# A change to a kernel

A Trainium2 kernel in raw Bass. Each change is traced through the code before it is run; then its result is given, and at the end why.

## The inputs

From the reference program:

~~~python
D_MODEL = 2048
BATCH = 1
SEQ = 256
DEPTH = 1
MIX_WIDTH = D_MODEL
RWKV_WIDTH = MIX_WIDTH // 2
RWKV_HEAD = 64
RWKV_HEADS = RWKV_WIDTH // RWKV_HEAD
DECAY_LORA = 64
AAA_LORA = 64
GATE_LORA = 160
RWKV_LN_EPS = 64e-5
ATT_WIDTH = MIX_WIDTH - RWKV_WIDTH
ATT_HEAD = 128
ATT_HEADS = ATT_WIDTH // ATT_HEAD
ATT_KV_HEADS = 2
IDX_HEADS = 16
IDX_HEAD = 64
TOPK_MAX = 256
Q_BLOCK = 128
ROPE_THETA = 500000.0
N_MEM = 256
CROSS_HEADS = 4
CROSS_HEAD = 128
D_FF = 4 * D_MODEL
NORM_EPS = 1e-5
RWKV_SPLITS = (RWKV_WIDTH, RWKV_WIDTH, RWKV_WIDTH, DECAY_LORA, AAA_LORA, GATE_LORA)
ATT_SPLITS = (ATT_WIDTH, ATT_KV_HEADS * ATT_HEAD, ATT_KV_HEADS * ATT_HEAD,
              IDX_HEADS * IDX_HEAD, IDX_HEAD, IDX_HEADS)
RWKV_COLS = sum(RWKV_SPLITS)
ATT_COLS = sum(ATT_SPLITS)
IN_COLS = RWKV_COLS + ATT_COLS
GRID_W = 64
CTX_LEN = 256
N_MIXERS = 3
N_MOD = 6
EPS = 1e-6
NEG_INF = -1e30
D_FF_2 = 5632
FFN_CONV = 3
CHUNK = 128
A_WIDTH = 2 * D_MODEL
A_GROUPS = 16
NA_HEADS = 16
def setup_inputs(seed=0):
    out = dict(first_inputs(seed))
    for name, value in second_inputs(seed + 1).items():
        if name != "x":
            out[name + "_2"] = value
    return out
def setup_inputs(seed=0):
    import zlib
    import numpy as np
    out = dict(_drawn_inputs(seed))
    spreads = {}
    factors = {'a0': 3.11,
     'k_k': 3.615,
     'lnx_w': 5.928,
     'lnx_b': 6.297,
     'norm_cross': 8.0,
     'norm_mem': 8.0,
     'norm_mlp': 7.546,
     'ffn_conv_b_2': 5.219}
    for name, (base, spread) in spreads.items():
        noise = np.random.default_rng([zlib.crc32(name.encode()), seed]).standard_normal(out[name].shape)
        drawn = base * np.exp(spread * noise) if base else spread * noise
        out[name] = jnp.asarray(drawn.astype(out[name].dtype))
    for name, factor in factors.items():
        out[name] = (out[name] * factor).astype(out[name].dtype)
    return out
~~~

## The kernel

This version passes the check below. Parts that the changes do not touch are left out, as marked.

~~~python
from contextlib import ExitStack
import numpy as np
import concourse.bass as bass
from concourse import mybir
F32 = mybir.dt.float32
F32R = mybir.dt.float32r
I32 = mybir.dt.int32
U8 = mybir.dt.uint8
ALU = mybir.AluOpType
ACT = mybir.ActivationFunctionType
AX_X = mybir.AxisListType.X
P = 128
T = 256
D = 2048
DC = D // P
HEAD = 64
RW = 1024
RWT = RW // P
# ... lines 19 to 22 left out
RING = 4
SLOT = 1024
EPS_1 = 1e-5
# ... lines 26 to 51 left out
NT = 48
TW = T + 1
C_ID, C_ONES, C_BLK1, C_BLK64, C_ROPE, C_ROPEI, C_DUP, C_DUPR = range(8)
class Steps:
    def __init__(self, sems, names):
        self.sems, self.names, self.next = sems, names.split(), [0] * len(sems)
    def wait(self, eng, g, i, name):
        eng.wait_ge(self.sems[g], len(self.names) * i + self.names.index(name) + 1)
    def done(self, ins, g, name):
        assert self.names[self.next[g]] == name, (self.names[self.next[g]], name)
        self.next[g] = (self.next[g] + 1) % len(self.names)
        ins.then_inc(self.sems[g], 1)
def make_mixers(nc, at, sem, A, K, e):
    proj, par, col, one, ps, ident, act_in = (e[x] for x in "proj par col one ps ident act_in".split())
    apart = e["apart"]
    O1, O2, O3 = e["O_HI"], e["O_ACT"] + 16 * K, e["O_KV"]
# ... lines 68 to 119 left out
    RD = steps("rwkv_d", "r0 r k0 k v0 v kr kq ld cs cp km kv kk am k2 bp bo at rt b0 bt kt tb l0 l1 l2 l3 m0 x0 xt0 "
                         "m1 m2 xt1 x1 m3 xt2 x2 m4 xt3 x3 m5 xt4 x4 xt5 zw r2 mt1 mt2 n0 n1 n2 s2a s2b s3a s3b "
                         "ya yb yc yq ve vi yn yw yo yg lo")
    RA = steps("rwkv_a", "sg aa gg e1 e2 e3 root ta c1 c2 c3 c4 c5 za ac y1 vr hi")
# ... lines 124 to 141 left out
    def sync(sp):
# ... lines 143 to 147 left out
        for g in lanes:
            sp.wait_ge(RD.sems[g], RWKV_ALL)
# ... lines 150 to 153 left out
    def gpsimd(pool):
        k = [0]
        def link(ins):
            ins.then_inc(tab_p, 1)
            k[0] += 1
            pool.wait_ge(tab_p, k[0])
# ... lines 160 to 164 left out
        pool.wait_ge(e["evac_done"], e["p_done"])
# ... lines 166 to 168 left out
        link(pool.tensor_copy(tp[:, 2, :], posi[:, :]))
        ang, rnd = tp[:, 0, :], tp[:, 1, :]
        for q in range(4):
            link(pool.tensor_scalar(ang, tp[:, 2, :], col("inv_freq", q // 2), None, ALU.mult))
            cosine = q % 2 == 0
            link(pool.tensor_scalar(rnd, ang, 1 / two_pi, 0.25 if cosine else 0.0, ALU.mult, ALU.add))
            link(pool.tensor_scalar(rnd, rnd, magic, None, ALU.add))
            link(pool.tensor_scalar(rnd, rnd, -magic, None, ALU.add))
            for c in (c1, c2, c3):
                link(pool.tensor_scalar(tab[:, q, :], rnd, -c, None, ALU.mult))
                link(pool.tensor_tensor(ang, ang, tab[:, q, :], ALU.add))
            link(pool.tensor_scalar(ang, ang, np.pi / 2 if cosine else 0.0, 3.1415925, ALU.add, ALU.min))
            link(pool.tensor_scalar(tab[:, q, :], ang, -3.1415925, None, ALU.max))
        for g in lanes:
            ID.wait(pool, g, 3, "a3")
        for b, (src, pre) in enumerate(((sc, "c"), (bias, "d"))):
            if b:
                JD.wait(pool, 0, 0, "bi")
            for tb in range(2):
                v = src[:, 0:P] if tb == 0 else src[:, P:384]
                JP.done(pool.affine_select(out=v, in_=v, pattern=[[-1, P * (tb + 1)]], compare_op=ALU.is_ge,
                                           fill=-1e30, base=P * tb, channel_multiplier=1), 0, f"{pre}{tb}")
    def scalar(act):
# ... lines 192 to 194 left out
        with act.Fori(0, 4) as i:
            for g in lanes:
                n = 2 * i + g
                RT.wait(act, g, i, "lora")
                RA.done(act.activation(lda[g][:, 0, :], ps[:, 4 * g, 0:T], ACT.Sigmoid, bias=col("w0", n)), g, "sg")
                RA.done(act.activation(lda[g][:, 1, :], ps[:, 4 * g, T:2 * T], ACT.Sigmoid, bias=col("a0", n)), g, "aa")
                RA.done(act.activation(gg[g][:, :], ps[:, 4 * g + 1, 0:T], ACT.Copy), g, "gg")
            for g in lanes:
                RD.wait(act, g, i, "cp")
                RA.done(act.activation(dec[g][:, 0, :], cs[g][:, :], ACT.Exp), g, "e1")
                RA.done(act.activation(dec[g][:, 1, :], cs[g][:, :], ACT.Exp, scale=-1.0), g, "e2")
                RA.done(act.activation(dec[g][:, 2, :], lda[g][:, 0, :], ACT.Exp), g, "e3")
            for g in lanes:
                RD.wait(act, g, i, "km")
                RA.done(act.activation(rn[g][:, :], rn[g][:, :], ACT.Sqrt), g, "root")
# ... lines 210 to 232 left out
            for g in lanes:
                RD.wait(act, g, i, "yg")
                apart(act)
# ... lines 236 to 244 left out
        with act.Fori(0, 2) as i:
            for k in range(6):
# ... lines 247 to 252 left out
                if 1 <= k <= 4:
# ... lines 254 to 258 left out
                    apart(act)
                    HA.done(act.activation(one(act_in[:, bass.ds(8 + 4 * i + q, 1), 0:T]), ps[:, 4 * (q % 2) + 3, 0:T],
                                           ACT.Copy), 0, f"h{q}")
    def shifted(dve, dst, tile, mu, first, second):
        if isinstance(tile, int):
# ... lines 264 to 266 left out
        first(dve.tensor_tensor(dst, before, now, ALU.subtract))
        second(dve.scalar_tensor_tensor(dst, dst, mu, now, ALU.mult, ALU.add))
    def vector(dve):
        c_half = float(np.exp(-0.5))
        dve.wait_ge(mk_in, 32)
        dve.wait_ge(e["evac_done"], e["p_done"])
        k = [0]
        def link(ins):
            ins.then_inc(pre_d, 1)
            k[0] += 1
            dve.wait_ge(pre_d, k[0])
        for q in range(3):
            shifted(dve, lx[:, q, :], T_LORA + q, col("mu", 24 + q), link, link)
        link(dve.tensor_scalar(omka, col("k_a", 0, RWT), -1.0, 1.0, ALU.mult, ALU.add))
        with dve.Fori(0, 4) as i:
# ... lines 282 to 285 left out
            for g in lanes:
                for q, x in enumerate("rkv"):
                    shifted(dve, rkv[g][:, q, :], 8 * q + 2 * i + g, col("mu", 8 * q + 2 * i + g),
                            lambda ins: do(g, x + "0", ins), lambda ins: do(g, x, ins))
            for g in lanes:
                do(g, "kr", dve.tensor_scalar(kk[g][:, :], rkv[g][:, 1, :], col("k_k", 2 * i + g), None, ALU.mult))
# ... lines 292 to 301 left out
            for g in lanes:
                n = 2 * i + g
                t = lambda q: tmp[g][:, q, :]
                RA.wait(dve, g, i, "root")
                do(g, "kv", dve.reciprocal(rn[g][:, :], rn[g][:, :]))
                do(g, "kk", dve.tensor_tensor(kk[g][:, :], kk[g][:, :], rn[g][:, :], ALU.mult))
                do(g, "am", dve.tensor_scalar(t(0), lda[g][:, 1, :], col("k_a", n), par[:, bass.ds(COL["spare"] + 16 + n, 1)],
                                              ALU.mult, ALU.add))
                do(g, "k2", dve.tensor_tensor(t(1), rkv[g][:, 1, :], t(0), ALU.mult))
                do(g, "bp", dve.scalar_tensor_tensor(t(2), rkv[g][:, 0, :], col("r_k", n), t(1), ALU.mult, ALU.mult))
# ... lines 312 to 316 left out
                do(g, "at", dve.scalar_tensor_tensor(ar[g][:, 0, :], kk[g][:, :], -1.0, dec[g][:, 2, :], ALU.mult, ALU.mult),
                   False)
# ... lines 319 to 390 left out
            for g in lanes:
# ... lines 392 to 394 left out
                do(g, "vi", dve.reciprocal(rn[g][:, :], rn[g][:, :]))
                do(g, "yn", dve.tensor_tensor(y, y, rn[g][:, :], ALU.mult))
                do(g, "yw", dve.tensor_scalar(y, y, col("lnx_w", n), col("lnx_b", n), ALU.mult, ALU.add))
# ... lines 398 to 453 left out
        with dve.Fori(0, 2) as i:
# ... lines 455 to 468 left out
            for k in range(6):
# ... lines 470 to 481 left out
                if 1 <= k <= 4:
                    q = k - 1
                    HA.wait(dve, 0, i, f"eb{q}")
                    hd_(f"rc{q}", dve.reciprocal(sx_[:, q, 2:4], sx_[:, q, 2:4]), True)
# ... lines 486 to 493 left out
    def tensor(pe):
        pe.wait_ge(pre_a, 2)
        pe.wait_ge(mk_in, 32)
        with pe.Fori(0, 4) as i:
# ... lines 498 to 513 left out
            for g in lanes:
                RD.wait(pe, g, i, "kt")
                for q, src in enumerate((ar[g][:, 0, :], bk[g][:, 0, :], bk[g][:, 1, :], rkv[g][:, 2, :])):
                    for c in range(2):
                        at_ = (2 * (q % 2) + c) * P
                        ins = pe.transpose(ps[:, 4 * g + 2 + q // 2, at_:at_ + P], src[:, c * P:(c + 1) * P], ident[:, :])
# ... lines 520 to 579 left out
            for c in (1, 2):
                for g in lanes:
# ... lines 582 to 584 left out
                    apart(pe)
# ... lines 586 to 590 left out
            for g in lanes:
                RD.wait(pe, g, i, "s3b")
                apart(pe)
# ... lines 594 to 606 left out
        for g in lanes:
            pe.wait_ge(RD.sems[g], RWKV_ALL)
# ... lines 609 to 631 left out
        with pe.Fori(0, 2) as i:
# ... lines 633 to 642 left out
            for k in range(5):
# ... lines 644 to 651 left out
                if k >= 1:
# ... lines 653 to 657 left out
                    HT.done(ins, 0, f"pt{q}")
                    HA.wait(pe, 0, i, f"pc{q}")
                    o = ps[:, 4 * (q % 2) + 3, :]
                    pe.matmul(o[:, 0:P], vs[:, 0, :], pt[q % 2][:, 0, :], start=True, stop=True)
                    pe.matmul(o[:, P:T], vs[:, 0, :], pt[q % 2][:, 1, :], start=True, stop=False)
# ... lines 663 to 677 stand in the diff
            if p < S:
# ... lines 679 to 686 stand in the diff
        if iters > 1:
            with eng.Fori(0, iters - 1) as i:
                body(i, False)
        body(iters - 1, True)
    return loop
# ... lines 692 to 700 left out
class Lin:
    def __init__(self, n0, g0, lens, iters):
        self.n0, self.g0, self.lens, self.iters, self.S = n0, g0, lens, iters, sum(lens)
        self.ends = [sum(lens[:k + 1]) for k in range(len(lens))]
        assert n0 % RING == 0 and self.S % RING == 0 and (iters == 1 or len(lens) % 2 == 0)
    def slot(self, i, p):
        return self.n0 + i * self.S + p
    def group(self, i, g):
        return self.g0 + i * len(self.lens) + g
    def tile(self, i, g, t):
        return 4 * self.group(i, g) + t
    def bank(self, g, t):
        return 4 * ((self.g0 + g) % 2) + t
def build(nc, A, out):
# ... lines 715 to 717 left out
    def sems(names):
        return [sem(x) for x in names.split()]
# ... lines 720 to 722 left out
    K = 1024
    def at(name, shape, off, dt=F32, end=None):
        size = 4
        for d in shape[1:]:
            size *= d
        assert off + size <= (room if end is None else end), (name, off, size)
        return nc.alloc_sbuf_tensor_at(name, shape, dt, offset=base + off)
    O_RAW, O_HI, O_LO, O_XN, O_ACT, O_P = 16 * K, 32 * K, 48 * K, 64 * K, 96 * K, 128 * K
    O_KV = O_P + (NT * TW * 4 + 31) // 32 * 32
    O_ADA = O_KV + 8 * K
    O_PAR = O_ADA + 8 * K
    O_TMP = O_PAR + (NPAR * 4 + 31) // 32 * 32
    h = at("h", [P, DC, T], 0)
    raw = at("raw", [P, RING, SLOT], O_RAW)
    whi = at("whi", [P, RING, SLOT], O_HI, F32R)
    wlo = at("wlo", [P, RING, SLOT], O_LO, F32R)
    xn = at("xn", [P, DC, 2 * T], O_XN, F32R)
    act_in = at("act_in", [P, DC, 2 * T], O_ACT, F32R)
    proj = at("proj", [P, NT, TW], O_P)
    kv = at("kv", [P, 8, T], O_KV)
    adaw = at("adaw", [P, 2, SLOT], O_ADA)
    par = at("par", [P, NPAR], O_PAR)
    hl = at("hl", [P, 4, T], O_TMP)
# ... lines 746 to 752 stand in the diff
    silu_c = at("silu_c", [P, DC], O_TMP + 11 * K + 512)
    zero = at("zero", [P, 1], O_TMP + 11 * K + 576)
    ada = at("ada", [P, 24, 512], O_P)
    memx = at("memx", [P, DC, T], O_P + 32 * K)
    qx = at("qx", [P, 4, T], O_P + 32 * K)
    vx = at("vx", [P, 4, 2, P], O_P + 36 * K)
# ... lines 759 to 764 stand in the diff
    wst = at("wst", [P, 16, P], O_P + 40 * K, end=O_KV)
    bsb = at("bsb", [P, 16, P], O_KV)
    zc = at("zc", [P, 4, T + 2], O_P)
    yc = at("yc", [P, 4, T], O_P + 8 * K)
    fin = at("fin", [P, DC, T], O_P + 16 * K)
    ps = ctx.enter_context(nc.psum_tensor("ps", [P, 8, 512], F32))
    def col(name, j=0, n=1):
        c = COL[name] + j
        return par[:, bass.ds(c, n)] if not isinstance(c, int) else par[:, c:c + n]
    def one(x):
        return x.rearrange("p a c -> p (a c)")
    L, n, g = {}, 0, 0
    for name, it, lens in [("w_in", 6, [8, 8]), ("mix_out", 1, [8] * 4), ("kv", 1, [8, 8]), ("q", 1, [8]),
                           ("o", 1, [2] * 4), ("mlp", 4, [8] * 8), ("a_v", 4, [8, 8]), ("a_uo", 2, [8] * 8),
                           ("ffn", 2, [8] * 12), ("ffn_tail", 1, [8] * 6 + [6] * 4)]:
        L[name] = Lin(n, g, lens, it)
# ... lines 781 to 786 stand in the diff
    hi_done, lo_done, slot_used, tile_done, hl_done, evac_done = sems(
        "hi_done lo_done slot_used tile_done hl_done evac_done")
    ada_sum, ada_red, mod_done = sems("ada_sum ada_red mod_done")
# ... lines 790 to 796 stand in the diff
    m_t, m_a, m_d = sems("m_t m_a m_d")
# ... lines 798 to 812 stand in the diff
    mixer = make_mixers(nc, at, sem, A, K, dict(O_HI=O_HI, O_ACT=O_ACT, O_KV=O_KV, proj=proj, par=par,
                                                col=col, one=one, ps=ps, ident=ident, act_in=act_in,
                                                evac_done=evac_done, apart=apart, par_in=par_in,
                                                O_HL=O_TMP,
                                                p_done=8 + 4 * 12))
    stat_bank = {nm: L[ph].bank(0, 0) for nm, ph in [("mix", "w_in"), ("mem", "mix_out"), ("cross", "q"),
                                                     ("mlp", "mlp"), ("final", "a_v"), ("g0", "a_v"), ("av", "a_uo"),
                                                     ("g1", "ffn")]}
    stat_bank["out"] = L["ffn_tail"].bank(10, 0)
    norm_after = {"mem": L["mix_out"].g0, "cross": L["q"].g0, "mlp": L["mlp"].g0, "final": L["a_v"].g0,
                  "g0": L["a_v"].g0, "av": L["a_uo"].g0, "g1": L["ffn"].g0, "out": L["ffn_tail"].g0 + 10}
    ada_bank = stat_bank["final"] + 1
    FT = {"ffn": 0, "ffn_tail": 64}
    FC = {"ffn": 0, "ffn_tail": 32}
    def tile_wait(eng, lin, i, g, t):
        if t < 3:
            eng.wait_ge(tile_done, 3 * lin.group(i, g) + t + 1)
        else:
            eng.wait_ge(slot_used, lin.slot(i, lin.ends[g]) + RING)
# ... lines 832 to 852 left out
    def cross_vector(dve):
        XT.wait(dve, 0, 0, "vt1")
        XD.done(dve.tensor_copy(vx[:, 2:4, :, :], ps[:, 7, :].rearrange("p (a b c) -> p a b c", a=2, b=2)), 0, "v1")
        for k in range(6):
# ... lines 857 to 866 left out
            if 1 <= k <= 4:
                q = k - 1
                XA.wait(dve, 0, 0, f"e{q}1")
                XD.done(dve.reciprocal(stx[:, q, 2:4], stx[:, q, 2:4]), 0, f"rc{q}")
# ... lines 871 to 879 left out
    def cross_tensor(pe):
        for b in range(2):
            for hh in range(2):
                for m in range(2):
                    ins = pe.transpose(ps[:, 4 * b + 3, (2 * hh + m) * P:(2 * hh + m + 1) * P],
                                       kv[:, 4 + 2 * b + hh, m * P:(m + 1) * P], ident[:, :])
            XT.done(ins, 0, f"vt{b}")
        def scores(k):
            if k >= 2:
                XD.wait(pe, 0, 0, f"sm{k - 2}")
            for b in range(2):
                ins = pe.matmul(ps[:, 4 * (k % 2), b * T:(b + 1) * T], qx[:, k, b * P:(b + 1) * P], kv[:, k, :],
# ... lines 892 to 914 left out
    MT = Steps(sems("mix_t0 mix_t1"), "turn mix")
    MA = Steps(sems("mix_a0 mix_a1"), "turned")
    MD = Steps(sems("mix_d0 mix_d1"), "scaled s0 s1")
# ... lines 918 to 923 left out
    def mixing_vector(dve):
        with dve.Fori(0, 8) as i:
            for r in range(2):
                MD.done(dve.tensor_tensor(vstat[:, r, :, :], vmix[:, bass.ds(4 * i + 2 * r, 2), :],
                                          rstd[:, :].unsqueeze(1).to_broadcast([P, 2, T]), ALU.mult), r, "scaled")
            for r in range(2):
                MT.wait(dve, r, i, "mix")
                for q in range(2):
                    MD.done(dve.scalar_tensor_tensor(
                        vmix[:, bass.ds(4 * i + 2 * r + q, 1), :].rearrange("p a (n t) -> p (a n) t", n=2),
                        ps[:, 4 * r + 1, q * T:(q + 1) * T].rearrange("p (n t) -> p n t", n=2),
                        col("g_v", 4 * i + 2 * r + q),
                        bsb[:, bass.ds(2 * i + r, 1), :].to_broadcast([P, 2, P]), ALU.mult, ALU.add), r, f"s{q}")
    def mixing_tensor(pe):
        with pe.Fori(0, 8) as i:
# ... lines 939 to 945 left out
            for r in range(2):
# ... lines 947 to 950 left out
                MT.done(ins, r, "mix")
    block = ctx.enter_context(nc.Block())
    @block.sync
    def _(sp):
# ... lines 955 to 964 left out
        def stream(n0, n1, ada0=0, per=0):
            with sp.Fori(0, (n1 - n0) // 4) as q:
                for r in range(4):
                    load(n0 + 4 * q + r, r)
# ... lines 969 to 971 left out
        first = L["mix_out"].n0
        stream(0, first)
        for r in range(RING):
            load(first + r, r)
# ... lines 976 to 979 left out
        for nm, nxt in [("mix_out", "kv"), ("kv", "q"), ("q", "o"), ("o", "mlp"), ("mlp", "a_v")]:
            if nm == "mix_out":
                stream(first + 4, L[nxt].n0, 4, 4)
            else:
                stream(L[nm].n0, L[nxt].n0, *ADA_AT[nm])
        stream(L["a_v"].n0, NSLOT)
        for q in range(4):
            sp.wait_ge(fin_done, 4 * q + 4)
            sp.dma_start(out[:, 4 * q:4 * q + 4, :], fin[:, 4 * q:4 * q + 4, :]).then_inc(out_in, 16)
        sp.wait_ge(out_in, 64)
    @block.gpsimd
# ... lines 991 to 1022 stand in the diff
        act.dma_start(ident[:, :], A["const"][:, C_ID, :]).then_inc(const_in, 16)
        act.dma_start(ones[:, :], A["const"][:, C_ONES, :]).then_inc(const_in, 16)
        mixer["loads"](act)
        loop = looped(act)
        def split(lin):
            def f(i, p):
                r = p % RING
                act.wait_ge(w_landed[r], 16 * (lin.n0 // 4 + i * (lin.S // 4) + p // 4 + 1))
                act.wait_ge(slot_used, lin.slot(i, p) + 1)
                act.activation(whi[:, r, :], raw[:, r, :], ACT.Copy).then_inc(hi_done, 1)
            return f
        def half(lin, i, g, t):
            tile_wait(act, lin, i, g, t)
            act.wait_ge(evac_done, lin.tile(i, g, t) + 5)
            act.activation(hl[:, t, :], ps[:, lin.bank(g, t), T:2 * T], ACT.Copy).then_inc(hl_done, 1)
        def squares(src, n0):
            for j in range(DC):
                if n0 + j >= 4:
                    act.wait_ge(ss_done, n0 + j - 3)
                act.activation(tt[:, j % 4, :], src[:, j, :], ACT.Square).then_inc(sq_done, 1)
        def norm(nm):
            act.wait_ge(rt_done, NORM[nm] + 1)
            act.activation(root, half_x, ACT.Sqrt, scale=-2.0).then_inc(rs_done, 1)
        def prepare(nm, shift=None):
            for j in range(DC):
                act.wait_ge(xp_done, XP[nm] + j + 1)
                b = zero[:, :] if shift is None else mod[:, shift + j:shift + j + 1]
                act.activation(xn[:, j, 0:T], tt[:, j % 4, :], ACT.Identity, bias=b).then_inc(xh_done, 1)
# ... lines 1051 to 1059 stand in the diff
            act.wait_ge(r_done, AI[nm] + 16 * i + m + 1)
# ... lines 1061 to 1067 stand in the diff
        act.wait_ge(cols_zero, 2)
        act.activation(silu_c[:, :], col("c", 0, DC), ACT.Silu).then_inc(silu_done, 1)
        norm("mix")
        prepare("mix")
        run("w_in", half)
# ... lines 1073 to 1076 left out
        squares(memx, SQ["mem"][0])
        norm("mem")
        prepare("mem")
        run("mix_out", lambda lin, i, g, t: staged(t, lambda t: half(lin, i, g, t), residual("mix_out", i, 0)(g)))
        run("kv", half)
        norm("cross")
        prepare("cross")
# ... lines 1084 to 1086 left out
        norm("mlp")
        prepare("mlp")
        def mlp(lin, i, g, t):
            if g < 4:
                staged(t, lambda t: half(lin, i, g, t), lambda t: high("mlp", i, 4 * g + t))
            else:
# ... lines 1093 to 1102 stand in the diff
        act.dma_start(bsb[:, :, :], A["bsb"]).then_inc(mix_in, 16)
        prepare("g0", 0)
        def a_v(lin, i, g, t):
            def gelu(t):
                m = 8 * i + 4 * g + t
                act.wait_ge(evac_done, lin.tile(i, g, t) + 9)
                apart(act)
                act.activation(one(vmix[:, bass.ds(m, 1), :]), tt[:, t, :], ACT.Gelu_apprx_tanh).then_inc(v_done, 1)
                act.wait_ge(v_done, m + 1)
                apart(act)
                act.activation(tt[:, t, :], one(vmix[:, bass.ds(m, 1), :]), ACT.Square).then_inc(sq_done, 1)
            staged(t, lambda t: half(lin, i, g, t), gelu)
        run("a_v", a_v)
        norm("av")
        mixing_scalar(act)
        def a_uo(lin, i, g, t):
            def gelu(t):
                act.wait_ge(evac_done, lin.tile(i, g, t) + 9)
                act.activation(tt[:, t, :], tt[:, t, :], ACT.Gelu_apprx_tanh).then_inc(g_done, 1)
            if g < 4:
                staged(t, lambda t: half(lin, i, g, t), gelu, lambda t: high("a_uo", i, 4 * g + t))
            else:
                staged(t, lambda t: half(lin, i, g, t), residual("a_uo", i, 4)(g))
        run("a_uo", a_uo)
        norm("g1")
        prepare("g1", 48)
        def ffn(nm, up):
            def f(lin, i, g, t):
                if g >= up:
                    return staged(t, lambda t: half(lin, i, g, t), residual(nm, i, up)(g))
                k4 = FT[nm] + 4 * (len(lin.lens) - 4) * i + 4 * g
                def middle(t):
                    act.wait_ge(evac_done, lin.tile(i, g, t) + 9)
                    apart(act)
                    a = FC[nm] + 16 * i + 2 * g + t % 2
                    c = COL["conv"] + 8 * a + 4 * (t // 2)
                    w = lambda q: par[:, c + q:c + q + 1] if isinstance(c, int) else par[:, bass.ds(c + q, 1)]
                    act.activation(yc[:, t, :], zc[:, t, 1:T + 1], ACT.Identity, bias=w(3), scale=w(1))\
# ... lines 1141 to 1150 left out
        run("ffn", ffn("ffn", 8))
        run("ffn_tail", ffn("ffn_tail", 6))
        norm("out")
    @block.vector
    def _(dve):
        dve.sem_inc(lo_done, RING)
        dve.sem_inc(evac_done, 8)
        dve.sem_inc(ada_sum, 3)
        loop = looped(dve)
        def split(lin, ada_at=None):
            def f(i, p):
                r = p % RING
                n = lin.slot(i, p)
                dve.wait_ge(hi_done, n + 1)
                dve.tensor_tensor(wlo[:, r, :], raw[:, r, :], whi[:, r, :].bitcast(F32), ALU.subtract)\
                   .then_inc(lo_done, 1)
                if ada_at and (ada_at[1] == 4 or p % 2):
                    sum_ada(lin, i, *ada_at, p if ada_at[1] == 4 else p // 2)
            return f
        def sum_ada(lin, i, a0, per, m):
            more = lin.S * per // 4
# ... lines 1172 to 1174 left out
            for c in range(2):
                dst = ada[:, a, :] if isinstance(a, int) else one(ada[:, bass.ds(a, 1), :])
# ... lines 1177 to 1181 left out
                    dve.wait_ge(ada_sum, 2 * n + c + 3)
                    ins = dve.scalar_tensor_tensor(dst, w, s, dst, ALU.mult, ALU.add)
                ins.then_inc(ada_sum, 1)
        def add(lin, i, g, t, dst):
# ... lines 1186 to 1206 stand in the diff
                s = zero[:, :] if shift is None else mod[:, shift + j:shift + j + 1]
# ... lines 1208 to 1214 stand in the diff
            low(DC - 1)
        def residual(nm, i, down, gate=None):
# ... lines 1217 to 1223 stand in the diff
                        ins = dve.tensor_tensor(h[:, m, :], h[:, m, :], tt[:, t, :], ALU.add)
                    else:
                        ins = dve.scalar_tensor_tensor(h[:, m, :], tt[:, t, :], mod[:, gate + m:gate + m + 1],
                                                       h[:, m, :], ALU.mult, ALU.add)
                    ins.then_inc(h_sum, 1)
                return q
            return f
        def low(nm, i, m):
            dve.wait_ge(ah_done, AI[nm] + 16 * i + m + 1)
            dve.tensor_tensor(act_in[:, m, T:2 * T], tt[:, m % 4, :], act_in[:, m, 0:T].bitcast(F32), ALU.subtract)\
# ... lines 1234 to 1240 stand in the diff
        prepare("mix", h, lambda j: col("norm_mix", j))
        dve.wait_ge(silu_done, 1)
        dve.wait_ge(cols_zero, 2)
        run("w_in", lambda lin, i, g, t: add(lin, i, g, t, one(proj[:, bass.ds(8 * i + 4 * g + t, 1), 1:TW])
                                             if not isinstance(i, int) else proj[:, 8 * i + 4 * g + t, 1:TW]))
        mixer["vector"](dve)
        dve.wait_ge(mem_in, 16)
        norm("mem", EPS_1)
        prepare("mem", memx, lambda j: col("norm_mem", j))
        run("mix_out", lambda lin, i, g, t: residual("mix_out", i, 0)(g)(t), ADA_AT["mix_out"])
        run("kv", lambda lin, i, g, t: add(lin, i, g, t, kv[:, 4 * g + t, :]), ADA_AT["kv"])
        norm("cross", EPS_1)
        prepare("cross", h, lambda j: col("norm_cross", j))
        run("q", lambda lin, i, g, t: add(lin, i, g, t, qx[:, t, :]), ADA_AT["q"])
        dve.wait_ge(evac_done, 8 + 4 * L["o"].g0)
        cross_vector(dve)
        run("o", lambda lin, i, g, t: residual("o", i, 0)(g)(t), ADA_AT["o"])
        norm("mlp", EPS_1)
        prepare("mlp", h, lambda j: col("norm_mlp", j))
# ... lines 1260 to 1266 stand in the diff
                   .then_inc(r_done, 1)
            if g < 4:
                staged(t, up, lambda t: low("mlp", i, 4 * g + t))
# ... lines 1270 to 1279 stand in the diff
        for q, nm in ((16, "norm_g0"), (64, "norm_g1")):
# ... lines 1281 to 1286 stand in the diff
        def a_v(lin, i, g, t):
            dve.wait_ge(ss_done, SQ["av"][0] + 8 * i + 4 * g + t - 3)
            add(lin, i, g, t, tt[:, t, :])
        run("a_v", a_v)
        norm("av", EPS_2, 4096)
        dve.wait_ge(v_done, 32)
        dve.wait_ge(mix_in, 32)
        mixing_vector(dve)
        for r in range(2):
# ... lines 1296 to 1302 stand in the diff
                dve.wait_ge(g_done, 16 * i + m + 1)
                v = vmix[:, 16 * i + m, :] if isinstance(i, int) else one(vmix[:, bass.ds(16 * i + m, 1), :])
                dve.tensor_tensor(tt[:, t, :], tt[:, t, :], v, ALU.mult).then_inc(r_done, 1)
            if g < 4:
                staged(t, u, times_s, lambda t: low("a_uo", i, 4 * g + t))
            else:
                residual("a_uo", i, 4, 32)(g)(t)
        run("a_uo", a_uo)
        norm("g1", EPS_2)
        prepare("g1", h, lambda j: mod[:, 96 + DC + j:97 + DC + j], 48)
# ... lines 1313 to 1315 left out
        def ffn(nm, up):
            def f(lin, i, g, t):
                if g >= up:
                    return residual(nm, i, up, 80)(g)(t)
                k4 = FT[nm] + 4 * (len(lin.lens) - 4) * i + 4 * g
                def z(t):
                    add(lin, i, g, t, zc[:, t, 1:T + 1])
                def taps(t):
                    a = FC[nm] + 16 * i + 2 * g + t % 2
                    c = COL["conv"] + 8 * a + 4 * (t // 2)
                    w = lambda q: par[:, c + q:c + q + 1] if isinstance(c, int) else par[:, bass.ds(c + q, 1)]
                    dve.wait_ge(y_done, k4 + t + 1)
                    dve.scalar_tensor_tensor(yc[:, t, :], zc[:, t, 0:T], w(0), yc[:, t, :], ALU.mult, ALU.add)\
                       .then_inc(y_sum, 1)
                    dve.wait_ge(y_sum, 2 * (k4 + t) + 1)
                    dve.scalar_tensor_tensor(yc[:, t, :], zc[:, t, 2:T + 2], w(2), yc[:, t, :], ALU.mult, ALU.add)\
                       .then_inc(y_sum, 1)
# ... lines 1333 to 1339 stand in the diff
                def lo(t):
                    if t >= 2:
                        low(nm, i, 2 * g + t - 2)
                staged(t, z, taps, product, lo)
            return f
        run("ffn", ffn("ffn", 8))
        run("ffn_tail", ffn("ffn_tail", 6))
        norm("out", EPS_2)
        for j in range(DC):
            dve.scalar_tensor_tensor(fin[:, j, :], h[:, j, :], col("final_g", j), rstd[:, :], ALU.mult, ALU.mult)\
               .then_inc(fin_done, 1)
    @block.tensor
    def _(pe):
        pe.sem_inc(slot_used, RING)
        def group(lin, i, g, x, ready):
            p0 = lin.ends[g] - lin.lens[g]
            for s in range(lin.lens[g]):
                r = (p0 + s) % RING
                pe.wait_ge(lo_done, lin.slot(i, p0 + s) + 1 + RING)
                for c in range(2):
                    kc = 2 * s + c
                    first, last = kc == 0, kc == 2 * lin.lens[g] - 1
                    if ready:
                        pe.wait_ge(ready[0], ready[1] + kc + 1)
                    for t in range(4):
                        if first:
                            pe.wait_ge(evac_done, lin.tile(i, g, t) + 1)
                        b = lin.bank(g, t)
                        w = slice(c * 512 + t * P, c * 512 + (t + 1) * P)
                        if not last:
                            pe.matmul(ps[:, b, :], whi[:, r, w], x[:, kc, :], start=first, stop=False)
# ... lines 1371 to 1376 left out
        def run(nm, x, ready):
            lin = L[nm]
            def body(i, _):
                for g in range(len(lin.lens)):
                    xx, rd = (x(g), ready(i, g)) if callable(x) else (x, ready)
                    group(lin, i, g, xx, rd)
            if lin.iters > 1:
                with pe.Fori(0, lin.iters) as i:
                    body(i, False)
            else:
                body(0, True)
        def stat(nm, after=None):
            b = stat_bank[nm]
            pe.wait_ge(ss_done, SQ[nm][1])
            if after is not None:
                pe.wait_ge(evac_done, 4 * after + 1)
            pe.matmul(ps[:, b, 0:T], ones[:, :], ss[:, :], start=True, stop=True).then_inc(stat_done, 1)
        pe.wait_ge(const_in, 32)
        stat("mix")
        run("w_in", xn, (xn_ready, XP["mix"]))
        mixer["tensor"](pe)
        pe.wait_ge(mixer["lo"], mixer["lo_all"])
        stat("mem")
        run("mix_out", act_in, None)
        run("kv", xn, (xn_ready, XP["mem"]))
        stat("cross", L["q"].g0)
        run("q", xn, (xn_ready, XP["cross"]))
        pe.wait_ge(evac_done, 8 + 4 * L["o"].g0)
        cross_tensor(pe)
        XD.wait(pe, 0, 0, "lo3")
        run("o", act_in, None)
# ... lines 1408 to 1423 stand in the diff
        pe.wait_ge(evac_done, 8 + 4 * L["a_uo"].g0)
        mixing_tensor(pe)
        for r in range(2):
            MD.wait(pe, r, 7, "s1")
        run("a_uo", lambda g: xn if g < 4 else act_in,
            lambda i, g: {4: (ai_ready, AI["a_uo"] + 16 * i)}.get(g))
        stat("g1", L["ffn"].g0)
        run("ffn", lambda g: xn if g < 8 else act_in,
            lambda i, g: {0: (xn_ready, XP["g1"]), 8: (ai_ready, AI["ffn"] + 16 * i)}.get(g))
        run("ffn_tail", lambda g: xn if g < 6 else act_in,
            lambda i, g: {6: (ai_ready, AI["ffn_tail"])}.get(g))
        stat("out", L["ffn_tail"].g0 + 10)
# ... lines 1436 to 1438 left out
def _slots(w, groups):
    rows = w.shape[0]
    outs = []
    for cols in groups:
        parts = [w[:, a:b] if b > a else np.zeros((rows, a - b), w.dtype) for a, b in cols]
        g = np.concatenate(parts, 1) if len(parts) > 1 else parts[0]
        assert g.shape[1] == 512, g.shape
        outs.append(g.reshape(rows // 256, 2, P, 512).transpose(0, 2, 1, 3).reshape(rows // 256, P, SLOT))
# ... lines 1447 to 1450 left out
def _arrays(x):
# ... lines 1452 to 1463 left out
    up, down = f["w_up"][0], f["w_down"][0]
    for q in range(4):
        s += _plain(up, D * q, D)
        s += _plain(down, r0=D * q, r1=D * q + D)
# ... lines 1468 to 1486 left out
    put("norm_final", _chunks(f["norm_final"]))
# ... lines 1488 to 1497 left out
    for q, (width, half) in enumerate(((128, 16), (64, 8))):
        inv = (np.float32(THETA) ** (-np.arange(half, dtype=np.float32) / np.float32(half))).astype(np.float32)
        p = np.arange(P) % width
# ... lines 1501 to 1526 left out
    tiles = lambda w: w.reshape(w.shape[0], RWT, P).transpose(1, 0, 2)
    lora[:, 0:64, 0] = tiles(f["w_decay_up"][0])
    lora[:, 64:128, 1] = tiles(f["a_up"][0])
    lora[:, :, 2] = tiles(f["g_up"][0][0:128])
    lora[:, 0:32, 3] = tiles(f["g_up"][0][128:160])
    feat = lambda v: np.ascontiguousarray(v.T.reshape(DC, P, T).transpose(1, 0, 2))
    return {
        "xT": feat(f["x"][0]), "memT": feat(f["mem"][0]), "pos": f["positions"].astype(np.int32), "stream": stream,
# ... lines 1535 to 1538 left out
def kernel(**inputs):
# ... lines 1540 to 1545 left out
    out = nc.dram_tensor("out", (P, DC, T), F32, kind="ExternalOutput").ap()
# ... lines 1547 to 1550 left out
~~~

## The check

Each version is built for the chip and then run in the instruction-level simulator with its race detector on. The run must end, and the outputs must be finite and agree with the reference within bounds. A version can fail by a data race, a semaphore race, a deadlock, NaN or inf, wrong values, a read of memory that it has not written, or a refusal by the build. The simulator fills memory that was never written with NaN and refuses most reads of bytes that still belong to an earlier tile. The race detector takes semaphore waits and drains, with what follows from them, as order. Queue order serves between TensorE's matmuls and transposes, except in the row-tile case below; on another engine it does not order a compute instruction's write after an earlier compute instruction's read, whatever the distance. It also counts as data races, when nothing orders them, two engines on one PSUM bank and 32-partition quadrant, reads included; two matmuls from different row tiles of one tiling mode into one bank and quadrant; and two Pool instructions in which different Q7 cores both read or both write the same 16 partitions, the cores being counted from each operand's start partition. A wait on an engine's compute instruction covers its earlier compute instructions. Most reads of SBUF or PSUM bytes last written under another tensor's name are refused, padding included.

## Change 1, to the kernel above

~~~diff
--- before.py
+++ after.py
@@ -663,15 +663,15 @@
                     HT.done(pe.matmul(o[:, P:T], vs[:, 1, :], pt[q % 2][:, 2, :], start=False, stop=True), 0, f"o{q}")
     return dict(sync=sync, gpsimd=gpsimd, scalar=scalar, vector=vector, tensor=tensor, loads=loads,
                 lo=HD.sems[0], lo_all=2 * len(HD.names))
-def schedule(loop, iters, lens, split, evac):
-    S = sum(lens)
+def schedule(loop, iters, lens, split, evac, primed=False, ahead=None, aside=None):
+    S, R = sum(lens), RING + 1
     due, end = {}, 0
     for g, ln in enumerate(lens):
         end += ln
         for t in range(4):
-            due.setdefault(end + 1 + (t * ln) // 8, []).append((g, t))
-    R = max(due) - S + 1
-    for p in range(R):
+            due.setdefault(max(R, end + 1 + (t * ln) // 8), []).append((g, t))
+    assert max(due) < S + R
+    for p in range(RING if primed else 0, R):
         split(0, p)
     def body(i, last):
         for p in range(R, S + R):
@@ -679,8 +679,12 @@
                 split(i, p)
             elif not last:
                 split(i + 1, p - S)
+            elif ahead and p - S < RING:
+                ahead(0, p - S)
             for g, t in due.get(p, ()):
                 evac(i, g, t)
+            if aside:
+                aside(p)
     loop(iters, body)
 def looped(eng):
     def loop(iters, body):
@@ -746,7 +750,7 @@
     tt = at("tt", [P, 4, T], O_TMP + 4 * K)
     ss = at("ss", [P, T], O_TMP + 8 * K)
     rstd = at("rstd", [P, T], O_TMP + 9 * K)
-    half_x, root = hl[:, 0, :], hl[:, 1, :]
+    half_x, root, rstd2 = hl[:, 0, :], hl[:, 1, :], hl[:, 2, :]
     ident = at("ident", [P, P], O_TMP + 10 * K)
     ones = at("ones", [P, P], O_TMP + 10 * K + 512)
     mod = at("mod", [P, 96 + 2 * DC], O_TMP + 11 * K)
@@ -759,6 +763,8 @@
     sx = at("sx", [P, 2, 2, T], O_P + 40 * K)
     pxt = at("pxt", [P, 2, 4, P], O_P + 44 * K)
     stx = at("stx", [P, 4, 4], O_PAR + 4 * (COL["spare"]))
+    tg = at("tg", [P, 4, T], O_KV)
+    sg = at("sg", [P, T], O_KV + 4 * K)
     vmix = at("vmix", [P, AWC, T], O_P)
     vstat = at("vstat", [P, 2, 2, T], O_P + 32 * K)
     vtok = at("vtok", [P, 2, 4, P], O_P + 36 * K)
@@ -781,6 +787,8 @@
         n += it * sum(lens)
         g += it * len(lens)
     NSLOT = n
+    AHEAD = {"mix_out": "kv", "kv": "q", "q": "o", "o": "mlp", "mlp": "a_v", "a_v": "a_uo", "a_uo": "ffn",
+             "ffn": "ffn_tail"}
     ADA_AT = {"mix_out": (0, 4), "kv": (32, 4), "q": (48, 4), "o": (56, 4), "mlp": (64, 2)}
     w_landed = [sem(f"w_landed{r}") for r in range(RING)]
     ada_landed = [sem(f"ada_landed{r}") for r in range(2)]
@@ -790,7 +798,7 @@
     par_in, h_in, const_in, mem_in, mix_in, out_in = sems("par_in h_in const_in mem_in mix_in out_in")
     sq_done, ss_done, stat_done, rt_done, rs_done, rstd_done = sems(
         "sq_done ss_done stat_done rt_done rs_done rstd_done")
-    xp_done, xh_done, xn_ready = sems("xp_done xh_done xn_ready")
+    rs2_done, xp_done, xh_done, xn_ready = sems("rs2_done xp_done xh_done xn_ready")
     h_sum, r_done, ah_done, ai_ready, g_done, v_done = sems("h_sum r_done ah_done ai_ready g_done v_done")
     cols_zero, silu_done, h_normed, fin_done = sems("cols_zero silu_done h_normed fin_done")
     x_t, x_a, x_d = sems("x_t x_a x_d")
@@ -798,15 +806,17 @@
     y_done, y_sum, s_done, pads = sems("y_done y_sum s_done pads")
     NORM = {nm: k for k, nm in enumerate(["mix", "mem", "cross", "mlp", "final", "g0", "av", "g1", "out"])}
     SQ, k = {}, 0
-    for nm, c in [("mix", 16), ("mem", 16), ("cross", 16), ("mlp", 16), ("final", 64), ("g0", 16), ("av", 32),
-                  ("g1", 32), ("out", 48)]:
+    for nm, c in [("mix", 16), ("mem", 16), ("cross", 16), ("mlp", 16), ("final", 32), ("av", 32), ("g1", 16),
+                  ("out", 16)]:
         SQ[nm] = (k, k + c)
         k += c
     XP = {nm: 16 * k for k, nm in enumerate(["mix", "mem", "cross", "mlp", "g0", "g1"])}
     HS = {"mix_out": (0, "cross"), "o": (16, "mlp"), "mlp": (32, "final"), "a_uo": (96, "g1"),
           "ffn": (128, "out"), "ffn_tail": (160, "out")}
     SQ_AT = {"mix_out": SQ["cross"][0], "o": SQ["mlp"][0], "mlp": SQ["final"][0], "a_uo": SQ["g1"][0],
-             "ffn": SQ["out"][0], "ffn_tail": SQ["out"][0] + 32}
+             "ffn": SQ["out"][0], "ffn_tail": SQ["out"][0]}
+    def sums_h(nm, i):
+        return nm != "ffn" and isinstance(i, int) and i == L[nm].iters - 1
     AI = {"mlp": 0, "a_uo": 64, "ffn": 96, "ffn_tail": 128}
     def apart(eng):
         eng.nop(nofuse=True)
@@ -991,32 +1001,26 @@
     def _(pool):
         pool.memset(proj[:, :, 0:1], 0.0).then_inc(cols_zero, 1)
         pool.memset(zero[:, :], 0.0).then_inc(cols_zero, 1)
-        def sum_squares(nm, reps, tiles=16):
+        def sum_squares(nm):
             n0 = SQ[nm][0]
             if NORM[nm] > 0:
                 pool.wait_ge(stat_done, NORM[nm])
-            def body(i, _):
-                for q in range(tiles):
-                    m = n0 + tiles * i + q
-                    pool.wait_ge(sq_done, m + 1)
-                    if not isinstance(m, int) or m > 0:
-                        pool.wait_ge(ss_done, m)
-                    if q == 0:
-                        apart(pool)
-                        pool.tensor_copy(ss[:, :], tt[:, 0, :]).then_inc(ss_done, 1)
-                    else:
-                        pool.tensor_tensor(ss[:, :], ss[:, :], tt[:, q % 4, :], ALU.add).then_inc(ss_done, 1)
-            looped(pool)(reps, body)
-        sum_squares("mix", 1)
+            for m in range(*SQ[nm]):
+                q, two = m - n0, nm == "final"
+                pool.wait_ge(sq_done, m + 1)
+                if m:
+                    pool.wait_ge(ss_done, m)
+                acc, new, first = (ss, tt[:, q % 4, :], q == 0)
+                if two:
+                    acc, new, first = (sg, tg[:, q // 2 % 4, :], q == 1) if q % 2 else (ss, tt[:, q // 2 % 4, :], q == 0)
+                if first:
+                    pool.tensor_copy(acc[:, :], new).then_inc(ss_done, 1)
+                else:
+                    pool.tensor_tensor(acc[:, :], acc[:, :], new, ALU.add).then_inc(ss_done, 1)
+        sum_squares("mix")
         mixer["gpsimd"](pool)
-        sum_squares("mem", 1)
-        sum_squares("cross", 1)
-        sum_squares("mlp", 1)
-        sum_squares("final", 4)
-        sum_squares("g0", 1)
-        sum_squares("av", 1, 32)
-        sum_squares("g1", 2)
-        sum_squares("out", 3)
+        for nm in ("mem", "cross", "mlp", "final", "av", "g1", "out"):
+            sum_squares(nm)
     @block.scalar
     def _(act):
         act.dma_start(par[:, :], A["par"]).then_inc(par_in, 16)
@@ -1051,9 +1055,15 @@
         def residual(nm, i, down):
             def f(g):
                 def q(t):
-                    m = HS[nm][0] + 16 * i + 4 * (g - down) + t
-                    act.wait_ge(h_sum, m + 1)
-                    act.activation(tt[:, t, :], h[:, 4 * (g - down) + t, :], ACT.Square).then_inc(sq_done, 1)
+                    if not sums_h(nm, i):
+                        return
+                    j = 4 * (g - down) + t
+                    act.wait_ge(h_sum, HS[nm][0] + 16 * i + j + 1)
+                    act.activation(tt[:, t, :], h[:, j, :], ACT.Square).then_inc(sq_done, 1)
+                    if nm == "mlp":
+                        if j >= 4:
+                            act.wait_ge(ss_done, SQ_AT[nm] + 2 * (j - 4) + 2)
+                        act.activation(tg[:, t, :], h[:, j, :], ACT.Square, scale=col("norm_final", j)).then_inc(sq_done, 1)
                 return q
             return f
         def high(nm, i, m):
@@ -1061,7 +1071,8 @@
             act.activation(act_in[:, m, 0:T], tt[:, m % 4, :], ACT.Copy).then_inc(ah_done, 1)
         def run(nm, evac):
             lin = L[nm]
-            schedule(loop, lin.iters, lin.lens, split(lin), lambda i, g, t: evac(lin, i, g, t))
+            schedule(loop, lin.iters, lin.lens, split(lin), lambda i, g, t: evac(lin, i, g, t),
+                     nm in AHEAD.values(), split(L[AHEAD[nm]]) if nm in AHEAD else None)
         act.wait_ge(h_in, 64)
         squares(h, 0)
         act.wait_ge(par_in, 16)
@@ -1093,10 +1104,6 @@
                 staged(t, lambda t: half(lin, i, g, t), residual("mlp", i, 4)(g))
         run("mlp", mlp)
         norm("final")
-        for j in range(DC):
-            act.wait_ge(h_normed, j + 1)
-            act.wait_ge(ss_done, SQ["g0"][0] + j - 3)
-            act.activation(tt[:, j % 4, :], h[:, j, :], ACT.Square).then_inc(sq_done, 1)
         norm("g0")
         act.wait_ge(mod_done, 3)
         act.dma_start(wst[:, :, :], A["wsT"]).then_inc(mix_in, 16)
@@ -1186,21 +1193,29 @@
             dve.wait_ge(hl_done, lin.tile(i, g, t) + 1)
             dve.tensor_tensor(dst, ps[:, lin.bank(g, t), 0:T], hl[:, t, :], ALU.add).then_inc(evac_done, 1)
         def norm(nm, eps, width=D):
-            dve.wait_ge(stat_done, NORM[nm] + 1)
+            dve.wait_ge(stat_done, NORM[nm] + (2 if nm == "final" else 1))
             b = stat_bank[nm]
             if nm in norm_after:
                 dve.wait_ge(evac_done, 8 + 4 * norm_after[nm])
-            dve.tensor_scalar(half_x, ps[:, b, 0:T], -0.5 / width, -0.5 * eps, ALU.mult, ALU.add).then_inc(rt_done, 1)
-            dve.wait_ge(rs_done, NORM[nm] + 1)
-            m = [4 * NORM[nm]]
+            m = [4 * NORM[nm] + (nm not in ("mix", "mem", "cross", "mlp", "final"))]
+            y = rstd[:, :] if nm != "g0" else rstd2
             def link(ins):
                 ins.then_inc(rstd_done, 1)
                 m[0] += 1
                 dve.wait_ge(rstd_done, m[0])
-            link(dve.reciprocal(rstd[:, :], root))
-            link(dve.tensor_tensor(root, rstd[:, :], rstd[:, :], ALU.mult))
+            if nm == "g0":
+                m[0] -= 1
+                link(dve.tensor_tensor(root, rstd[:, :], rstd[:, :], ALU.mult))
+                dve.tensor_tensor(half_x, ps[:, b, T:2 * T], root, ALU.mult).then_inc(rs2_done, 1)
+                dve.wait_ge(rs2_done, 1)
+                dve.tensor_scalar(half_x, half_x, -0.5 / width, -0.5 * eps, ALU.mult, ALU.add).then_inc(rt_done, 1)
+            else:
+                dve.tensor_scalar(half_x, ps[:, b, 0:T], -0.5 / width, -0.5 * eps, ALU.mult, ALU.add).then_inc(rt_done, 1)
+            dve.wait_ge(rs_done, NORM[nm] + 1)
+            link(dve.reciprocal(y, root))
+            link(dve.tensor_tensor(root, y, y, ALU.mult))
             link(dve.tensor_tensor(root, root, half_x, ALU.mult))
-            link(dve.scalar_tensor_tensor(rstd[:, :], root, 1.5, rstd[:, :], ALU.add, ALU.mult))
+            link(dve.scalar_tensor_tensor(y, root, 1.5, y, ALU.add, ALU.mult))
         def prepare(nm, src, gain, shift=None):
             def low(j):
                 dve.wait_ge(xh_done, XP[nm] + j + 1)
@@ -1208,7 +1223,13 @@
                 dve.scalar_tensor_tensor(xn[:, j, T:2 * T], tt[:, j % 4, :], s, xn[:, j, 0:T].bitcast(F32),
                                          ALU.add, ALU.subtract).then_inc(xn_ready, 1)
             for j in range(DC):
-                dve.scalar_tensor_tensor(tt[:, j % 4, :], src[:, j, :], gain(j), rstd[:, :], ALU.mult, ALU.mult)\
+                r = rstd[:, :]
+                if nm == "g0":
+                    dve.scalar_tensor_tensor(h[:, j, :], h[:, j, :], col("norm_final", j), rstd[:, :], ALU.mult, ALU.mult)\
+                       .then_inc(h_normed, 1)
+                    dve.wait_ge(h_normed, j + 1)
+                    r = rstd2
+                dve.scalar_tensor_tensor(tt[:, j % 4, :], src[:, j, :], gain(j), r, ALU.mult, ALU.mult)\
                    .then_inc(xp_done, 1)
                 if j:
                     low(j - 1)
@@ -1217,7 +1238,12 @@
             def f(g):
                 def q(t):
                     m = 4 * (g - down) + t
-                    dve.wait_ge(ss_done, SQ_AT[nm] + 16 * i + m - 3)
+                    if not sums_h(nm, i):
+                        dve.wait_ge(ss_done, SQ_AT[nm])
+                    elif nm == "mlp":
+                        dve.wait_ge(ss_done, SQ_AT[nm] + max(0, 2 * (m - 4) + 2))
+                    else:
+                        dve.wait_ge(ss_done, SQ_AT[nm] + max(0, m - 3))
                     add(L[nm], i, g, t, tt[:, t, :])
                     dve.wait_ge(evac_done, L[nm].tile(i, g, t) + 9)
                     if gate is None:
@@ -1234,7 +1260,8 @@
                .then_inc(ai_ready, 1)
         def run(nm, evac, ada_at=None):
             lin = L[nm]
-            schedule(loop, lin.iters, lin.lens, split(lin, ada_at), lambda i, g, t: evac(lin, i, g, t))
+            schedule(loop, lin.iters, lin.lens, split(lin, ada_at), lambda i, g, t: evac(lin, i, g, t),
+                     nm in AHEAD.values(), split(L[AHEAD[nm]], ADA_AT.get(AHEAD[nm])) if nm in AHEAD else None)
         dve.wait_ge(h_in, 64)
         dve.wait_ge(par_in, 16)
         norm("mix", EPS_1)
@@ -1260,7 +1287,7 @@
         def mlp(lin, i, g, t):
             def up(t):
                 m = 4 * g + t
-                dve.wait_ge(ss_done, SQ_AT["mlp"] + 16 * i)
+                dve.wait_ge(ss_done, SQ_AT["mlp"])
                 add(lin, i, g, t, tt[:, t, :])
                 dve.wait_ge(evac_done, lin.tile(i, g, t) + 9)
                 dve.scalar_tensor_tensor(tt[:, t, :], tt[:, t, :], 0.0, tt[:, t, :], ALU.max, ALU.mult)\
@@ -1270,10 +1297,6 @@
             else:
                 residual("mlp", i, 4)(g)(t)
         run("mlp", mlp, ADA_AT["mlp"])
-        norm("final", EPS_1)
-        for j in range(DC):
-            dve.scalar_tensor_tensor(h[:, j, :], h[:, j, :], col("norm_final", j), rstd[:, :], ALU.mult, ALU.mult)\
-               .then_inc(h_normed, 1)
         dve.wait_ge(ada_red, 1)
         dve.tensor_tensor(mod[:, 0:96], ps[:, ada_bank, 0:96], col("ada_b", 0, 96), ALU.add).then_inc(mod_done, 1)
         dve.wait_ge(mod_done, 1)
@@ -1281,6 +1304,7 @@
             dst = 96 if q == 16 else 96 + DC
             dve.scalar_tensor_tensor(mod[:, dst:dst + DC], mod[:, q:q + DC], 1.0, col(nm, 0, DC), ALU.add, ALU.mult)\
                .then_inc(mod_done, 1)
+        norm("final", EPS_1)
         norm("g0", EPS_2)
         dve.wait_ge(mod_done, 3)
         prepare("g0", h, lambda j: mod[:, 96 + j:97 + j], 0)
@@ -1296,7 +1320,7 @@
             MD.wait(dve, r, 7, "s1")
         def a_uo(lin, i, g, t):
             def u(t):
-                dve.wait_ge(ss_done, SQ_AT["a_uo"] + 16 * i)
+                dve.wait_ge(ss_done, SQ_AT["a_uo"])
                 add(lin, i, g, t, tt[:, t, :])
             def times_s(t):
                 m = 4 * g + t
@@ -1333,7 +1357,7 @@
                 def product(t):
                     if t >= 2:
                         m = 2 * g + t - 2
-                        dve.wait_ge(ss_done, SQ_AT[nm] + 16 * i)
+                        dve.wait_ge(ss_done, SQ_AT[nm])
                         dve.wait_ge(s_done, (2 * (len(lin.lens) - 4) * i + FT[nm] // 2) + 2 * g + t - 1)
                         dve.wait_ge(y_sum, 2 * (k4 + t) + 2)
                         dve.tensor_tensor(tt[:, m % 4, :], yc[:, t - 2, :], yc[:, t, :], ALU.mult).then_inc(r_done, 1)
@@ -1408,16 +1432,15 @@
         stat("mlp", L["mlp"].g0)
         run("mlp", lambda g: xn if g < 4 else act_in,
             lambda i, g: {0: (xn_ready, XP["mlp"]), 4: (ai_ready, AI["mlp"] + 16 * i)}.get(g))
-        stat("final", L["a_v"].g0)
         pe.wait_ge(ada_sum, 3 + 2 * 192)
-        pe.wait_ge(evac_done, 8 + 4 * L["a_v"].g0)
+        pe.wait_ge(evac_done, 4 * L["a_v"].g0 + 2)
         for a in range(24):
             for t in range(4):
                 ins = pe.matmul(ps[:, ada_bank, 4 * a + t:4 * a + t + 1], ada[:, a, t * P:(t + 1) * P], ones[:, 0:1],
                                 start=True, stop=True)
         ins.then_inc(ada_red, 1)
-        pe.wait_ge(rt_done, NORM["final"] + 1)
-        stat("g0")
+        stat("final", L["a_v"].g0)
+        pe.matmul(ps[:, stat_bank["final"], T:2 * T], ones[:, :], sg[:, :], start=True, stop=True).then_inc(stat_done, 1)
         run("a_v", xn, (xn_ready, XP["g0"]))
         stat("av", L["a_uo"].g0)
         pe.wait_ge(mix_in, 32)
~~~

### Trace

1. Hunks in order.
- `schedule`: R becomes RING+1 = 5; `due` is clamped to R; adds `primed`, `ahead` and an unused `aside`.
- `rstd2` = hl[:,2].
- `tg` (4 KiB) at O_KV and `sg` (1 KiB) at O_KV+4K.
- `AHEAD` map; semaphore `rs2_done`.
- SQ: final 32, no g0, g1 16, out 16. `SQ_AT` changes and `sums_h` is added.
- Pool `sum_squares` is unrolled; "final" alternates ss/tt with sg/tg.
- ACT `residual` squares only on the last iteration, plus a scaled square for mlp.
- ACT and DVE `run` pass the new arguments.
- ACT h_normed loop removed.
- DVE `norm` gains a g0 branch; `prepare` normalises h for g0; the waits on ss_done are rewritten.
- `mod` is computed before norm("final").
- PE: ada matmuls first, then two stat matmuls into bank b = stat_bank["final"].

2. Schedule, lens 8: dues are end+1..end+4, so max = S+4 < S+5. A non-last iteration splits (i+1, 0..4) and the next starts at p=5, so none is lost. The last runs `ahead(0, 0..3)`, and the primed phase begins with `range(4, 5)`. "w_in" is no key and "mix_out" no value of AHEAD, so the mixer's reuse of O_HI is untouched. For ffn_tail the max is 75 < 77.

3. Phase "o" (lens 2, S=8): dues 3,5,7,9 become 5,5,7,9. Does the late evacuation deadlock? split(4) and split(5) need slots 0 and 1 used, which is PE group 0; its banks were freed before "o" began. At p=5 groups 0 and 1 are evacuated in order, and group 1's slots 2 and 3 were split ahead. PE group 2 needs group 0's banks, now free. At p=8, mlp slot 0 needs o's slot 4, from group 2, whose banks were freed at p=5. No cycle.

4. Early splits elsewhere: `ahead` waits slot_used for slot n0−4, in the last group of the previous phase, whose banks were freed well before p=S. Cross and mixing tensors as printed do not touch raw, whi or wlo. The next split, p=4, needs the new phase's first slot used; it is issued after `prepare`, so PE has xn. The ada sums keep their order: kv 32..47, q 48..55, o 56..63, mlp 64..191. If eight sums fill one row, the early rows 4 to 8 end at O_P+18K, below qx at 32K; the lines that derive `a` are left out.

5. Square counts: mix 0, mem 16, cross 32, mlp 48, final 64–96, av 96–128, g1 128–144, out 144–160. ACT produces 16 for mix_out and o, 2×16 for mlp at i=3, 32 in a_v, 16 for a_uo at i=1, 16 for ffn_tail. `looped` hands the last iteration a Python int, so, `ffn` apart, `sums_h` is true exactly there.

6. The removed ss_done waits also ordered DVE's rewrite of tt after its own read. In a non-last iteration, does `add` into tt[t] race with the previous group's h update reading tt[t]? After the update for t, residual(t+1) issues an add and waits `evac_done, ...+9`, covering the earlier DVE instructions. Group g's t=0 read is thus covered at its t=1, and t=3's read by the next group's t=0 wait, before tt[3] is rewritten. `up` carries the same evac_done wait, and `product` a y_sum wait. ACT's `high` read is covered by `low` waiting ah_done.

7. mlp last iteration: for m=4 DVE waits 64+2, so pool has consumed tt[0] and tg[0]. For m=15 it waits 64+24, tile 11. ACT's tg write at j=4 waits 66, after pool's q=1 read of tg[0]. Pool's q=2j+1 reads `tg[:, q // 2 % 4]` = tg[j%4], matching ACT's t. ss starts at q=0 and sg at q=1, both by copy, so neither reads stale bytes. DVE at m needs the square of m−4, which ACT issued before the half of m; no deadlock shows. The dropped `apart(pool)` was a nop; the sq_done and ss_done waits remain.

8. O_KV bytes: the last kv readers are PE's cross matmuls. ACT reaches tg only after mlp tile_done, a later PE completion. Pool's sg write follows sq_done. The bsb DMA reuses the bytes after ACT's norm("g0"), whose rt_done = 6 follows DVE's wait on stat_done ≥ 6, so pool's reads of tg and PE's read of sg are done.

9. PE tail of mlp. The wait `4 * L["a_v"].g0 + 2` frees bank(0,1): tile 4(g0−2)+1 is evacuated at 8+4(g0−2)+2 = 4·g0+2, and `add` had waited hl_done, so ACT's read is over too. Bank b needs 4·g0+1, inside `stat`. The last mlp group uses the other four banks. The two stat matmuls share b with start=True on disjoint columns; the Trainium skill says the flag clears bits, not data, so the first result stays. sg is complete because `stat` waited ss_done 96. stat_done goes to 5, then 6.

10. DVE reads bank b+1 after ada_red while PE may write b: different banks. DVE reads b only at stat_done ≥ 6. PE's a_v matmuls wait xn_ready, which follows every norm read of b.

11. norm("g0") counters: final ends rstd_done at 20. For g0, m = 21−1 = 20, one link to 21, four more to 25; av starts at 4·6+1 = 25. rs2_done is incremented once. rt_done 6 leads ACT's Sqrt to rs_done 6; its overwrite of root follows rs2_done, so DVE's read of root is finished. The tensor_tensor has one PSUM input, which is legal. Arithmetic: Σ(h·nf)²·rstd²/2048 is the mean square of the normalised h, and the ACT square uses scale=nf.

12. rstd2 = hl[:,2]: the last mlp half and add are covered by `evac_done 8 + 4*norm_after`. a_v's first half into hl[:,2] waits for group 0, which consumed kc 0..15, hence all xn_ready, after every read of rstd2 in `prepare`.

13. prepare("g0"): the h write waits nothing new, but ACT's reads of h fed sq_done, pool, PE and stat_done, which DVE awaited. `h_normed` ≥ j+1 orders the read of h[j]; only the removed ACT loop waited on it otherwise. For tt[j%4], low(j−4) precedes instructions whose completion DVE has awaited. mod is ready: mod_done 3 is waited for before `prepare`.

14. a_v: the ss_done wait starts at 93 and reaches 96 at t=3; hl_done already implies `prepare` is over. Pool's av sum waits stat_done 6, after ss was read. The later `SQ_AT` waits (128, 144) equal completed totals, so none is unreachable.

15. No printed line gives a fault. The riskiest new access is the removed ordering on tt in non-last iterations, closed by the `evac_done ... + 9` wait in each residual; next is sg's matmul, closed by `stat`'s ss_done 96. Remaining doubt lies in `staged`, the sync loads and the ada row index, which are left out. The forecast is that the version passes.

Verdict before the run: it passes the check (chance of passing: 86 in 100).

### Result

The version passed the check.

## Why change 1 passed

A near version failed with a data race:

~~~text
PsumBankConflict: PSUM bank conflict (core 0): DVE READ(ps) and the earlier PE WRITE(ps) both use PSUM bank 4, partitions 0-31, and nothing orders them: the earlier instruction is PE instruction #7960 and engine DVE is only synchronized with PE instructions through #7959.
Prior Instruction I-16911 :  PE Matmult out=[dt.float32@ps_set+2304:[[4096, 128], [1, 256]]] in=[dt.float32@sg_76_set:[[256, 128], [1, 256]], dt.float32@ones_64_set:[[128, 128], [1, 128]]] start_tensor_calc=True stop_tensor_calc=True tile_size=(128, 128) tile_position=(0, 0)  update:S[stat_done]++1
[cut]
~~~

From that version to this one:

~~~diff
--- before.py
+++ after.py
@@ -1194,5 +1194,5 @@
             dve.tensor_tensor(dst, ps[:, lin.bank(g, t), 0:T], hl[:, t, :], ALU.add).then_inc(evac_done, 1)
         def norm(nm, eps, width=D):
-            dve.wait_ge(stat_done, NORM[nm] + 1)
+            dve.wait_ge(stat_done, NORM[nm] + (2 if nm == "final" else 1))
             b = stat_bank[nm]
             if nm in norm_after:
~~~

The easiest place to break is bank 4. `stat("final", ...)` writes its columns 0 to 255, and the added matmul from `sg` at once writes columns 256 to 511 of the same bank. DVE's `norm("final")` reads the first half. The two matmuls raise `stat_done` to 5 and then 6. `NORM["final"]` is 4, so `dve.wait_ge(stat_done, NORM[nm] + (2 if nm == "final" else 1))` waits for 6, after both writes.

The near version waited only for 5. Its message names the pair: a DVE read of `ps`, and the PE matmul reading `sg` and writing `ps_set+2304`, which is bank 4, column 256. DVE was synchronised only through #7959, and this write is #7960. Disjoint columns did not help. The deciding rule, in the message and in the Trainium skill's PSUM page alike, is that two engines on one bank and 32-partition quadrant need an order.

Before the change, PE's `rt_done` wait after `stat("final", ...)` held `stat("g0")` until DVE had read the bank. That wait was removed, so the `+ 2` replaces it. Later a_v matmuls wait on `xn_ready`, which follows both norm reads.

On a chip. No chip run of this version is shown, and a pass in the simulator leaves that open.

The trace in hindsight. The forecast was right. Step 10 decided it, with "DVE reads b only at stat_done ≥ 6", on step 9's count of 5, then 6.

Step 4 is false in "in the last group of the previous phase". For mlp after o, slot n0−4 is o's slot 4, in group 2 of groups 0 to 3, as step 3 has it. The conclusion survives, since group 2 is already issued.

The other counts recompute: dues 5, 5, 7, 9; squares 64–96 for final; links 20 and 25; 75 below 77.

The ada row index, `staged` and the sync loads rested on left-out lines. The pass settles those doubts for the simulator run only.

To carry over. When a second matmul is added into a PSUM bank that another engine reads, check that the reader's wait count covers the last write to that bank and quadrant, or that the later matmul waits until the reader has read, even where the columns differ.
